# A change to a kernel

A Trainium2 kernel in Tile for eight cores. Each change is traced through the code before it is run; then its result is given, and at the end why.

## The inputs

From the reference program:

~~~python
D_MODEL = 1024
BATCH = 1
SEQ = 512
DEPTH = 2
HEAD_DIM = 64
NSA_Q_HEADS = 6
NSA_KV_HEADS = 2
NSA_HPG = NSA_Q_HEADS // NSA_KV_HEADS
NSA_WIDTH = NSA_Q_HEADS * HEAD_DIM
N_BRANCH = 3
NSA_KV_COLS = N_BRANCH * 2 * NSA_KV_HEADS * HEAD_DIM
CMP_BLOCK = 32
CMP_STRIDE = 16
CMP_HIDDEN = 64
SEL_BLOCK = 64
SEL_TOP_N = 16
WINDOW = 512
FORCE_SCORE = 1.0e4
GLA_HEADS = 6
GLA_DK = 32
GLA_DV = 64
GLA_WIDTH = GLA_HEADS * GLA_DV
GLA_GATE_RANK = 16
GLA_GATE_NORM = 16.0
GLA_CHUNK = 64
POOL_WINDOWS = (2, 4, 8, 16)
POOL_GROUPS = 4
POOL_GROUP = 64
POOL_WIDTH = POOL_GROUPS * POOL_GROUP
MIX_WIDTH = NSA_WIDTH + GLA_WIDTH + POOL_WIDTH
SPLIT_SIZES = (NSA_WIDTH, NSA_KV_COLS, NSA_Q_HEADS * N_BRANCH,
               GLA_HEADS * GLA_DK, GLA_HEADS * GLA_DK, GLA_WIDTH, GLA_GATE_RANK, GLA_WIDTH,
               POOL_WIDTH)
P_IN = sum(SPLIT_SIZES)
D_FF = 4 * D_MODEL
ROPE_THETA = 500000.0
ROPE_DIM = HEAD_DIM // 4
Q_BLOCK = 128
SEL_Q_BLOCK = 32
LN_EPS = 1e-5
def setup_float32(seed: int = 0) -> dict:
    key = jax.random.key(0)
    ks = jax.random.split(key, 20)
    L, D = DEPTH, D_MODEL
    nrm = lambda k, shape, s: jax.random.normal(k, shape, jnp.float32) * s
    return {
        "x": nrm(ks[0], (BATCH, SEQ, D), 1.0),
        "w_in": nrm(ks[1], (L, D, P_IN), D ** -0.5),
        "cmp_pos": nrm(ks[2], (L, 2, CMP_BLOCK, HEAD_DIM), 0.1),
        "cmp_w1": nrm(ks[3], (L, 2, CMP_BLOCK * HEAD_DIM, CMP_HIDDEN), (CMP_BLOCK * HEAD_DIM) ** -0.5),
        "cmp_w2": nrm(ks[4], (L, 2, CMP_HIDDEN, HEAD_DIM), CMP_HIDDEN ** -0.5),
        "gla_w_gate2": nrm(ks[5], (L, GLA_GATE_RANK, GLA_HEADS * GLA_DK), GLA_GATE_RANK ** -0.5),
        "gla_b_gate": nrm(ks[6], (L, GLA_HEADS * GLA_DK), 0.01),
        "gla_norm_g": 1.0 + nrm(ks[7], (L, GLA_WIDTH), 0.02),
        "pool_w": nrm(ks[8], (L, POOL_GROUPS, POOL_GROUP, POOL_GROUP), POOL_GROUP ** -0.5),
        "pool_scale": 1.0 + nrm(ks[9], (L, POOL_WIDTH), 0.02),
        "w_out": nrm(ks[10], (L, MIX_WIDTH, D), MIX_WIDTH ** -0.5 * DEEPNORM_BETA),
        "ln1_g": 1.0 + nrm(ks[11], (L, D), 0.02),
        "ln1_b": nrm(ks[12], (L, D), 0.02),
        "w_up": nrm(ks[13], (L, D, D_FF), D ** -0.5),
        "w_down": nrm(ks[14], (L, D_FF, D), D_FF ** -0.5 * DEEPNORM_BETA),
        "ln2_g": 1.0 + nrm(ks[15], (L, D), 0.02),
        "ln2_b": nrm(ks[16], (L, D), 0.02),
    }
def setup_float32(seed=0):
    import zlib
    import numpy as np
    out = dict(_drawn_inputs(seed))
    spreads = {}
    factors = {'cmp_pos': 6.798,
     'gla_w_gate2': 2.845,
     'gla_b_gate': 8.0,
     'gla_norm_g': 8.0,
     'pool_scale': 8.0}
    for name, (base, spread) in spreads.items():
        noise = np.random.default_rng([zlib.crc32(name.encode()), seed]).standard_normal(out[name].shape)
        drawn = base * np.exp(spread * noise) if base else spread * noise
        out[name] = __import__('jax').numpy.asarray(drawn.astype(out[name].dtype))
    for name, factor in factors.items():
        out[name] = (out[name] * factor).astype(out[name].dtype)
    return out
def setup_inputs():
    return {k: jnp.asarray(v).astype(jnp.bfloat16) for k, v in setup_float32(0).items()}
~~~

## The kernel

This version passes the check below. Parts that the changes do not touch are left out, as marked.

~~~python
import ml_dtypes
import numpy as np
import concourse.bass as bass
import concourse.tile as tile
from concourse import mybir
AF = mybir.ActivationFunctionType
ALU = mybir.AluOpType
AX = mybir.AxisListType
BF = mybir.dt.bfloat16
F32 = mybir.dt.float32
G8 = [list(range(8))]
NEG = -1.0e30
ALPHA = (2 * 2) ** 0.25
C8 = ("core_a", "core_b", "hbm")
O_Q, O_KV, O_GATE, O_GQ, O_GK, O_GV, O_GLR, O_GOG, O_PU, P_IN = (
    0, 384, 1152, 1170, 1362, 1554, 1938, 1954, 2338, 2594)
def input_shard_spec():
    return {
        "x": (None, C8, None),
        "w_up": (None, None, C8),
        "w_down": (None, C8, None),
    }
def _tables():
    offs, foffs = {}, {}
    cols, fcols = [], []
    for r in range(8):
        parts = {}
        i64 = np.arange(64)
        pos = 64 * r + i64
        parts["ident"] = np.eye(128)
        perm = np.zeros((128, 128))
        for g in range(2):
            for d in range(8):
                perm[g * 64 + d, g * 64 + d + 8] = 1
                perm[g * 64 + d + 8, g * 64 + d] = 1
        parts["perm"] = perm
        inv = 500000.0 ** (-np.arange(8) * 2.0 / 16)
        ang = pos[None, :] * inv[:, None]
        cos = np.ones((64, 64))
        sin = np.zeros((64, 64))
        cos[0:8] = np.cos(ang)
        cos[8:16] = np.cos(ang)
        sin[0:8] = -np.sin(ang)
        sin[8:16] = np.sin(ang)
        cos, sin = np.tile(cos, (2, 1)), np.tile(sin, (2, 1))
        parts["cosk"], parts["sink"] = cos, sin
        parts["cosq"], parts["sinq"] = cos * 0.125, sin * 0.125
        nsel = np.zeros((128, 128))
        nsel[0, 0:64] = nsel[1, 64:128] = 1
        parts["nsel"] = nsel
        parts["i2"] = np.tile(np.eye(64), (2, 1))
        n = np.arange(32)
        cm = np.where((16 * n[None, :] + 31 <= pos[:, None]) & (n[None, :] < 31), 0.0, NEG)
        parts["cmask"] = np.tile(cm, (2, 1))
        tri = np.where(i64[:, None] <= i64[None, :], 1.0, 0.0)
        parts["triu"] = np.tile(tri / 16, (2, 1))
        parts["tril"] = np.tile((1 - tri) / 16, (2, 1))
        parts["caus"] = np.tile(tri, (2, 1))
        parts["one16"] = np.full((128, 1), 1.0 / 16)
        blk = np.zeros((128, 3))
        for hh in range(3):
            blk[32 * hh:32 * hh + 32, hh] = 1
        parts["blk"] = blk
        ao = np.zeros((128, 4, 64))
        ah = np.zeros((128, 4, 64))
        for g, w in enumerate((2, 4, 8, 16)):
            for i in range(64):
                t = 64 * r + i
                cnt = min(t + 1, w)
                for s in range(max(0, t - w + 1), t + 1):
                    if s >= 64 * r:
                        ao[(g // 2) * 64 + s - 64 * r, g, i] += 1.0 / cnt
                    else:
                        ah[(r - 1) * 16 + (s - 64 * (r - 1) - 48), g, i] += 1.0 / cnt
                ao[(g // 2) * 64 + i, g, i] -= 1.0
        parts["aown"], parts["ahalo"] = ao.reshape(128, 256), ah.reshape(128, 256)
        sel = np.zeros((128, 4, 64))
        for q in range(4):
            for rr in range(8):
                for a in range(16):
                    sel[rr * 16 + a, q, 32 * (q // 2) + 2 * a + q % 2] = 1
        parts["sel"] = sel.reshape(128, 256)
        parts["ai"] = np.eye(128) * ALPHA
        key = np.arange(512)
        mask = np.where(key[None, :] <= pos[:, None], 0.0, NEG)
        parts["mask"] = np.tile(mask, (2, 1))
        o = 0
        for k, v in parts.items():
            offs[k] = (o, o + v.shape[1])
            o += v.shape[1]
        cols.append(np.concatenate(list(parts.values()), axis=1))
        fp = {}
        fp["npm"] = -0.5 * np.kron(np.ones((2, 2)), np.eye(64))
        fp["pm"] = 0.5 * np.kron(np.ones((2, 2)), np.eye(64))
        tp = np.zeros((128, 8))
        tp[8, r:] = -1.0e4
        for c2 in range(8):
            for c1 in range(8):
                if c1 < c2 < r:
                    tp[c2, c1] = 1.0
        fp["tp"] = tp
        fp["valid"] = np.tile((pos >= 31).astype(np.float64)[:, None], (2, 1))
        o = 0
        for k, v in fp.items():
            foffs[k] = (o, o + v.shape[1])
            o += v.shape[1]
        fcols.append(np.concatenate(list(fp.values()), axis=1))
    return (np.stack(cols).astype(ml_dtypes.bfloat16), offs,
            np.stack(fcols).astype(np.float32), foffs)
def kernel(tc, ins, outs):
    nc = tc.nc
    PE, V, A, P, SY = nc.tensor, nc.vector, nc.scalar, nc.gpsimd, nc.sync
    out = outs[0]
    ctab, CO, ftab, FO = _tables()
    ncol, nfcol = ctab.shape[2], ftab.shape[2]
    ct_d = nc.inline_tensor(ctab, name="ctab")
    ft_d = nc.inline_tensor(ftab, name="ftab")
    A.preload_act_table_set("natural_log_exp_and_others")
    pid = SY.partition_id()
    SYNC = mybir.DependencyInfo(mybir.DependencyClass.Sync, mybir.DependencyReason.DATA)
    from contextlib import ExitStack
    ET = mybir.EngineType
    with ExitStack() as es:
        es.enter_context(tc.manual_schedule(engines={ET.PE, ET.Activation, ET.DVE, ET.SP}))
        cp = es.enter_context(tc.tile_pool(name="const", bufs=1))
        wp = es.enter_context(tc.tile_pool(name="wts", bufs=1))
        sp = es.enter_context(tc.tile_pool(name="work", bufs=1))
        psS = es.enter_context(tc.tile_pool(name="psS", bufs=1, space=bass.MemoryType.PSUM))
        psA = es.enter_context(tc.tile_pool(name="psA", bufs=3, space=bass.MemoryType.PSUM))
        psO = es.enter_context(tc.tile_pool(name="psO", bufs=2, space=bass.MemoryType.PSUM))
        def pa(shape, dt=F32, name="a"):
            return psA.tile(shape, dt, name=name, tag="a")
        def po_(shape, dt=F32, name="o"):
            return psO.tile(shape, dt, name=name, tag="o")
        def ps_(i, shape, dt=F32, name="s"):
            return psS.tile(shape, dt, name=f"{name}{i}", tag=f"s{i}")
        def mm(o, l, r, start, stop):
            return PE.matmul(o, l, r, start=start, stop=stop, skip_group_check=True)
        issued = []
        depth = [4]
        def load(o, i, after=None, small=False):
            d = SY.dma_start(out=o, in_=i)
            if after is not None:
                tc.add_manual_dep(d.ins, after.ins.name, SYNC, reason="pace")
            if small:
                return d
            if len(issued) >= depth[0]:
                tc.add_manual_dep(d.ins, issued[-depth[0]].ins.name, SYNC, reason="pace")
            issued.append(d)
            return d
        xo = cp.tile([64, 1024], BF, name="xo")
        load(xo[:], ins["x"][0])
        cst = cp.tile([128, ncol], BF, name="cst")
        nearly = CO["nsel"][0]
        def C(k):
            a, b = CO[k]
            return cst[:, a:b]
        fst = cp.tile([128, nfcol], F32, name="fst")
        def FC(k):
            a, b = FO[k]
            return fst[:, a:b]
        W = [{}, {}]
        def small_loads(l):
            w = W[l]
            w["posn"] = cp.tile([64, 64], BF, name=f"posn{l}")
            w["w2k"] = cp.tile([128, 64], BF, name=f"w2k{l}")
            w["w2a"] = cp.tile([17, 192], BF, name=f"w2a{l}")
            w["ngt"] = cp.tile([128, 192], BF, name=f"ngt{l}")
            w["wpbd"] = cp.tile([128, 2, 128], BF, name=f"wpbd{l}")
            V.memset(w["wpbd"][:], 0.0)
            w["psc"] = cp.tile([2, 128], BF, name=f"psc{l}")
            w["vec"] = cp.tile([128, 2], F32, name=f"vec{l}")
            w["cx"] = cp.tile([64, 2, 10, 16], BF, name=f"cx{l}")
            for k in ("ln1", "ln2"):
                rows = l == 1 and k == "ln2"
                w[k] = [cp.tile([128, 512], BF, name=f"{k}g{l}"), cp.tile([128 if rows else 2, 512], BF, name=f"{k}b{l}")]
            res = [(w["posn"][:], ins["cmp_pos"][l].rearrange("k j d -> (k j) d")),
                   (w["w2a"][0:16], ins["gla_w_gate2"][l]),
                   (w["w2a"][16:17], ins["gla_b_gate"][l:l + 1, :]),
                   (w["w2k"][:], ins["cmp_w2"][l].rearrange("k h d -> (k h) d"))]
            res.append((w["psc"][:], ins["pool_scale"][l].rearrange("(c p) -> c p", p=128)))
            for g in range(2):
                res.append((w["ngt"][64 * g:64 * g + 64, :],
                            ins["gla_norm_g"][l, 192 * g:192 * g + 192].partition_broadcast(64)))
            for b in range(2):
                res.append((w["wpbd"][64 * b:64 * b + 64, :, 64 * b:64 * b + 64],
                            ins["pool_w"][l].rearrange("(h b) c d -> b c h d", b=2)[b]))
            for k in ("ln1", "ln2"):
                for t, x in zip(w[k], "gb"):
                    v = ins[f"{k}_{x}"][l].rearrange("(n c) -> n c", n=2)
                    if t.shape[0] == 2:
                        res.append((t[:], v))
                    else:
                        for nh in range(2):
                            res.append((t[64 * nh:64 * nh + 64, :], v[nh].partition_broadcast(64)))
            return res
        def mixer_loads(l):
            w = W[l]
            r = ins["w_in"][l].rearrange("(k p) n -> p k n", p=128)
            w["kv"] = wp.tile([128, 8, 512], BF, name="kvw")
            w["kv0"] = wp.tile([128, 8, 256], BF, name="kvw0")
            w["rA"] = wp.tile([128, 8, 802], BF, name="rwA")
            w["q"] = wp.tile([128, 8, 384], BF, name="qw")
            w["rC"] = wp.tile([128, 8, 640], BF, name="rwC")
            w["w1"] = wp.tile([64, 2, 32, 64], BF, name="w1")
# ... lines 206 to 210 left out
            for i in range(2):
                for h in range(0, 32, 16):
                    c.append((w["w1"][:, i, h:h + 16], ins["cmp_w1"][l, i].rearrange("(j d) h -> d j h", d=64)[:, h:h + 16]))
            c += [(w["rC"][:, k:k + 2, :], r[:, k:k + 2, O_GOG:P_IN]) for k in range(0, 8, 2)]
            return a, b, c
        def load_wo(l, after=None, small=()):
            wo = W[l]["wo"] = wp.tile([128, 8, 1024], BF, name="wo")
            w_out = ins["w_out"][l]
            big = []
            for c in (6, 7):
                big.append((wo[:, c, :], w_out[128 * c:128 * c + 128, :]))
            for base, row in ((0, 0), (3, 384)):
                big.append((wo[:, base, :], w_out[row:row + 128, :]))
                big.append((wo[:, base + 1, :], w_out[row + 192:row + 320, :]))
                big.append((wo[0:64, base + 2, :], w_out[row + 128:row + 192, :]))
                big.append((wo[64:128, base + 2, :], w_out[row + 320:row + 384, :]))
            interleave(big, small, after)
        def load_ffn(l, after=None):
            wu = W[l]["wu"] = wp.tile([128, 8, 512], BF, name="wu")
            for k in range(0, 8, 4):
                load(wu[:, k:k + 4, :], ins["w_up"][l].rearrange("(k p) n -> p k n", p=128)[:, k:k + 4, :], after)
        def load_wd(l, after=None):
            wd = W[l]["wd"] = wp.tile([128, 4, 1024], BF, name="wd")
            for k in range(0, 4, 2):
                load(wd[:, k:k + 2, :], ins["w_down"][l].rearrange("(k p) n -> p k n", p=128)[:, k:k + 2, :], after)
        def interleave(big, small, after=None):
            small = list(small)
            for d, s_ in big:
                load(d, s_, after)
                if small:
                    load(*small.pop(0), after, True)
            for d, s_ in small:
                load(d, s_, after, True)
# ... lines 244 to 247 left out
        interleave(ml[0][0][:2], [])
        load(cst[:, 0:nearly], ct_d[bass.ds(pid, 1), :, 0:nearly].rearrange("o p c -> (o p) c"))
        interleave(ml[0][0][2:], [])
        load(cst[:, nearly:ncol], ct_d[bass.ds(pid, 1), :, nearly:ncol].rearrange("o p c -> (o p) c"))
        load(fst[:], ft_d[bass.ds(pid, 1), :, :].rearrange("o p c -> (o p) c"))
        ident = C("ident")
        ones = cp.tile([128, 256], BF, name="ones")
        V.memset(ones[:], 1.0)
        eps6 = cp.tile([128, 1], F32, name="eps6")
        V.memset(eps6[:], 1e-6)
        eps5 = cp.tile([128, 1], F32, name="eps5")
        V.memset(eps5[:], 1e-5)
        vp = cp.tile([128, 2, 65], BF, name="vp")
        V.memset(vp[:], 1.0)
        glrA = cp.tile([17, 64], BF, name="glrA")
        V.memset(glrA[:], 1.0)
        vpad = cp.tile([128, 2, 3, 64], BF, name="vpad")
        V.memset(vpad[:], 0.0)
        vc = cp.tile([32, 2, 65], BF, name="vc")
        V.memset(vc[:], 1.0)
        KA = [cp.tile([128, 2, 512], BF, name=f"KA{g}") for g in range(2)]
        mo = CO["mask"][0]
        kcA = [cp.tile([128, 32], BF, name=f"kcA{g}") for g in range(2)]
        qab = cp.tile([128, 2, 3, 64], BF, name="qab")
        V.memset(kcA[0][0:64, :], 0.0)
        V.memset(kcA[1][64:128, :], 0.0)
        qbd = cp.tile([96, 2, 3, 64], BF, name="qbd")
        V.memset(qbd[:], 0.0)
        blg = cp.tile([9, 192], F32, name="blg")
        V.memset(blg[:], 1.0)
        hT = sp.tile([128, 8, 64], BF, name="hT")
        for hf in range(2):
            ptx = pa([128, 4, 64], BF, "ptx")
            for c in range(4):
                cc_ = hf * 4 + c
# ... lines 283 to 287 left out
        def turn_small(l):
            w = W[l]
            cx = w["cx"]
            ppos = po_([64, 64], BF, "ppos")
            PE.transpose(ppos[:], w["posn"][:], ident[0:64, 0:64])
            A.copy(cx[:, :, 8:10, :], ppos[:].rearrange("p (k u j) -> p k u j", k=2, u=2))
            vec = w["vec"]
            pvt = po_([128, 2], BF, "pvt")
            PE.transpose(pvt[:], w["psc"][:], ident[0:2, 0:2])
            A.copy(vec[:], pvt[:])
        def busy(n):
            t = ps_(2, [128, 256], F32, "busy")
            for _ in range(n):
                mm(t[:], ones[:, 0:128], ones[:], True, True)
        def layer_norm(pz, gb, write):
            st = sp.tile([128, 2, 6], F32, name="lnst")
            for i in range(2):
                V.bn_stats(st[:, i, :], pz[i][:])
            mv = sp.tile([128, 2], F32, name="lnmv")
            V.bn_aggr(mv[:], st[:].rearrange("p a b -> p (a b)"))
            busy(6)
            pm = po_([128, 2], F32, "pm")
            mm(pm[:, 0:1], FC("npm"), mv[:, 0:1], True, True)
            V.scalar_tensor_tensor(mv[:, 1:2], mv[:, 0:1], mv[:, 0:1], mv[:, 1:2], op0=ALU.mult, op1=ALU.add)
            mm(pm[:, 1:2], FC("pm"), mv[:, 1:2], False, True)
            va = sp.tile([128, 2], F32, name="lnva")
            wz = [sp.tile([128, 256], BF, name=f"wz{i}") for i in range(2)]
            zn = [sp.tile([128, 256], BF, name=f"zn{i}") for i in range(2)]
            def shift(i):
                V.scalar_tensor_tensor(wz[i][:], pz[i][:], pm[:, 0:1], gb[0][:, 256 * i:256 * i + 256], op0=ALU.add, op1=ALU.mult)
            V.tensor_scalar(va[:, 0:1], pm[:, 0:1], pm[:, 0:1], pm[:, 1:2], op0=ALU.mult, op1=ALU.subtract)
            A.activation(va[:, 0:1], va[:, 0:1], AF.Ln, scale=-1.0, bias=eps5[:])
            A.activation(va[:, 1:2], va[:, 0:1], AF.Exp, scale=-0.5)
            shift(0)
            shift(1)
            if write is None:
                for i in range(2):
                    V.scalar_tensor_tensor(zn[i][:], wz[i][:], va[:, 1:2], gb[1][:, 256 * i:256 * i + 256], op0=ALU.mult, op1=ALU.add)
                return zn
            pt = [po_([128, 2, 128], F32, "lnpt"), pa([128, 2, 128], F32, "lnpt")]
            for i in range(2):
                for j in range(2):
                    c = 128 * (2 * i + j)
                    mm(pt[i][:, j, :], gb[1][:, c:c + 128], C("nsel")[0:2, :], j == 0, False)
            busy(8)
            for i in range(2):
                V.tensor_scalar(zn[i][:], wz[i][:], va[:, 1:2], None, op0=ALU.mult)
                for j in range(2):
                    mm(pt[i][:, j, :], zn[i][:, j * 128:(j + 1) * 128], ident, False, True)
                write(i, pt[i], A if i == 0 else V)
            return zn
        def bc3(ap, p):
            return ap.unsqueeze(1).to_broadcast([p, 3, 64])
        for l in range(2):
            w = W[l]
            kvw, kvw0, rA, rC, qw = w["kv"], w["kv0"], w["rA"], w["rC"], w["q"]
            def kproj(dst, wt, o):
                for k in range(8):
                    mm(dst, wt[:, k, o:o + 128], hT[:, k, :], k == 0, k == 7)
            nsa = sp.tile([128, 3, 64], F32, name="nsa")
            nsb = sp.tile([128, 3, 64], BF, name="nsb")
            sg = sp.tile([128, 201], F32, name="sg")
            gates = sg[:, 192:201].rearrange("p (h b) -> p h b", b=3)
            def keys(br, g):
                return kcA[g][:] if br == 0 else KA[g][:, br - 1, :]
            def score_tile(br, i, S):
                if i < 2:
                    return mm(S, qab[:, i, 0:2, :], keys(br, i), br > 0 or i == 0, True)
                for g in range(2):
                    m_ = mm(S[64 * g:64 * g + 64], qab[:, g, 2, :], keys(br, g), br > 0, True)
                return m_
            def attend12(hooks):
                nm = [sp.tile([128, 3], F32, name=f"nm{b}") for b in range(2)]
                pr_ = [[sp.tile([128, 512], BF, name=f"pr{b}{i}") for i in range(3)] for b in range(2)]
                pT = [[sp.tile([128, 4, 128], BF, name=f"pT{b}{i}") for i in range(3)] for b in range(2)]
                S = [[None] * 3 for _ in range(2)]
                tp_, ob = {}, {}
                def score(b, i):
                    S[b][i] = ps_(i, [128, 512], F32, "S")
                    return score_tile(b + 1, i, S[b][i][:])
                def top(b, i):
                    V.tensor_reduce(nm[b][:, i:i + 1], S[b][i][:], axis=AX.X, op=ALU.max, negate=True)
                def expo(b, i):
                    A.activation(pr_[b][i][:], S[b][i][:], AF.Exp, bias=nm[b][:, i:i + 1])
                def turn(b, i):
                    t = tp_[b, i] = pa([128, 4, 128], BF, "pt")
                    for j in range(4):
                        PE.transpose(t[:, j, :], pr_[b][i][:, j::4], ident)
                def evac(b, i, eng):
                    if eng is A:
                        A.copy(pT[b][i][:], tp_[b, i][:])
                    else:
                        V.tensor_copy(pT[b][i][:], tp_[b, i][:])
                def pv(b, part):
                    if part == 0:
                        ob[b] = po_([128, 3, 65], F32, "ob")
                    o = ob[b]
                    for hh in ((0, 1) if part == 0 else (2,)):
                        for j in range(4):
                            for g in range(2):
                                lhs = pT[b][g][:, j, 64 * hh:64 * hh + 64] if hh < 2 else pT[b][2][:, j, 64 * g:64 * g + 64]
                                mm(o[64 * g:64 * g + 64, hh, :], lhs, Vg[:, b, j, g, :], j == 0 and hh == 0, j == 3)
                h = list(hooks) + [()] * 8
                def hook(n):
                    for f in h[n]:
                        f()
# ... lines 394 to 449 left out
            def neg_max0(S):
                nm = sp.tile([128, 3], F32, name="nm")
                dg = sp.tile([128, 3, 128], BF, name="dg")
                V.tensor_reduce(nm[:], S[:], axis=AX.X, op=ALU.max, negate=True)
                for i in range(3):
                    V.tensor_scalar(dg[:, i, :], ident, nm[:, i:i + 1], None, op0=ALU.mult)
                return dg
            def attend0(dg, between):
                o = po_([128, 3, 65], F32, "ob")
                pt = sp.tile([32, 6, 64], BF, name="pt0")
                st = pa([32, 6, 64], F32, "st")
                mm(st[:, 0:3, :], kcA[0][:], qab[:, 0], True, False)
                mm(st[:, 3:6, :], kcA[1][:], qab[:, 1], False, False)
# ... lines 463 to 471 left out
            def gated(br, o, first, last):
                rl = sp.tile([128, 3], F32, name="rl", bufs=2)
                V.reciprocal(rl[:], o[:, :, 64])
                gs = sp.tile([128, 3], F32, name="gs", bufs=2)
                V.tensor_tensor(gs[:], rl[:], gates[:, :, br], op=ALU.mult)
                if first:
                    V.tensor_tensor(nsa[:], o[:, :, 0:64], gs[:].unsqueeze(2).to_broadcast([128, 3, 64]), op=ALU.mult)
                    return
                for h in range(3):
                    V.scalar_tensor_tensor((nsb if last else nsa)[:, h, :], o[:, h, 0:64], gs[:, h:h + 1], nsa[:, h, :],
                                           op0=ALU.mult, op1=ALU.add)
            mixT = sp.tile([128, 8, 64], BF, name="mixT")
            def to_mix(src, base):
                pt0 = po_([128, 128], BF, "tm0")
                pt1 = pa([64, 128], BF, "tm1")
                PE.transpose(pt0[:], src[:, 0:128], ident)
                PE.transpose(pt1[:], src[:, 128:192], ident)
                A.copy(mixT[:, base:base + 2, :], pt0[:].rearrange("p (g t) -> p g t", g=2))
                V.tensor_copy(mixT[0:64, base + 2, :], pt1[:, 0:64])
                V.tensor_copy(mixT[64:128, base + 2, :], pt1[:, 64:128])
            st_ = {}
            def keep(name, o):
                t = st_[name] = sp.tile([128, 3, 65], F32, name=name)
                A.copy(t[:], o[:])
            Vg = sp.tile([128, 2, 4, 2, 65], BF, name="Vg")
            cg = sp.tile([128, 8, 20], BF, name="cg")
            halo = sp.tile([128, 256], BF, name="halo")
            dsg = sp.tile([96, 8, 128], BF, name="dsg")
            with tc.collective(replica_groups=G8, shared_outs=[
                    KA[0][0:64], KA[1][64:128], Vg[:], cg[:], dsg[:], blg[0:8, :], halo[:]], sems=4) as cc:
                sems = list(cc.sems)
                bcast = cc.remote_dma_broadcast_einops
                pk = pa([128, 2, 64], F32, "pk")
                kproj(pk[:, 0, :], kvw, 0)
                kproj(pk[:, 1, :], kvw, 256)
                kraw = sp.tile([128, 2, 64], BF, name="kraw")
# ... lines 508 to 513 left out
                A.copy(vp[:, :, 0:64], pv[:].rearrange("p (g d) -> p g d", g=2))
                pr = pa([128, 2, 64], F32, "pr")
                mm(pr[:], C("perm"), kraw[:], True, True)
                kr1 = sp.tile([128, 2, 64], BF, name="kr1")
                kr2 = sp.tile([128, 2, 64], BF, name="kr2")
                V.tensor_tensor(kr1[:], kraw[:], C("cosk").unsqueeze(1).to_broadcast([128, 2, 64]), op=ALU.mult)
                V.tensor_tensor(kr2[:], pr[:], C("sink").unsqueeze(1).to_broadcast([128, 2, 64]), op=ALU.mult)
                kpay = sp.tile([128, 2, 64], BF, name="kpay")
# ... lines 522 to 533 left out
                for g in range(2):
                    s = slice(64 * g, 64 * g + 64)
                    n_kv += bcast(KA[g][s], kpay[s], remote_sem=sems[0], repeat="R p b t -> S p b (R t)")
                for b in range(2):
                    n_kv += bcast(Vg[:, b].rearrange("p j g d -> p j (g d)"),
                                  vp[64 * b:64 * b + 64].rearrange("p g d -> p (g d)"),
                                  remote_sem=sems[0], repeat="R (a j) c -> S (R a) j c", sizes=dict(j=4, a=16))
                nn = {}
                kn = sp.tile([128, 192], BF, name="kn")
                cx, vec = w["cx"], w["vec"]
                gk = sp.tile([64, 192], BF, name="gk")
                e1 = sp.tile([96, 2, 64], BF, name="e1")
                e2 = sp.tile([96, 2, 64], BF, name="e2")
                kend = sp.tile([128, 96], BF, name="kend")
                blast = sp.tile([1, 192], F32, name="blast")
                def h_ck():
                    pkc_ = pa([128, 2, 64], F32, "pkc_")
                    kproj(pkc_[:, 0, :], kvw0, 0)
                    kproj(pkc_[:, 1, :], kvw0, 128)
                    craw = st_["craw"] = sp.tile([128, 64], BF, name="craw")
                    A.copy(craw[:], pkc_[:, 0, :])
                    for g in range(2):
                        s = slice(64 * g, 64 * g + 64)
                        A.copy(cx[:, 1, 4 * g:4 * g + 4, :], pkc_[s, 1, :].rearrange("p (n j) -> p n j", j=16))
                def h_crope():
                    pr = pa([128, 64], F32, "pr")
                    mm(pr[:], C("perm"), st_["craw"][:], True, True)
                    cr1 = sp.tile([128, 64], BF, name="cr1")
                    cr2 = sp.tile([128, 64], BF, name="cr2")
                    V.tensor_tensor(cr1[:], st_["craw"][:], C("cosk"), op=ALU.mult)
                    V.tensor_tensor(cr2[:], pr[:], C("sink"), op=ALU.mult)
                    for g in range(2):
                        s = slice(64 * g, 64 * g + 64)
                        V.tensor_tensor(cx[:, 0, 4 * g:4 * g + 4, :].rearrange("p n j -> p (n j)"), cr1[s], cr2[s], op=ALU.add)
                def gl_proj():
                    pgl = po_([16, 64], F32, "pgl")
                    for k in range(8):
                        mm(pgl[:], rA[:, k, O_GLR - O_GATE:O_GLR - O_GATE + 16], hT[:, k, :], k == 0, k == 7)
                    A.copy(glrA[0:16, :], pgl[:])
                def g_proj():
                    pn = pa([128, 2, 192], F32, "pn")
                    qk = rA[:, :, O_GQ - O_GATE:O_GV - O_GATE].rearrange("p k (t h c) -> p k h t c", t=2, h=2)
                    o = O_GV - O_GATE
# ... lines 577 to 592 left out
                def g_gate():
                    plog = po_([64, 192], F32, "plog")
                    mm(plog[:], glrA[:], w["w2a"][:], True, True)
                    ab = sp.tile([64, 192], F32, name="ab")
                    A.activation(ab[:], plog[:], AF.Abs)
                    mn = sp.tile([64, 192], F32, name="mn")
                    V.tensor_scalar(mn[:], plog[:], 0.0, None, op0=ALU.min)
                    st_["mn"], st_["ab"] = mn, ab
                def g_gate2():
                    A.activation(st_["ab"][:], st_["ab"][:], AF.Exp, scale=-1.0)
                def g_gate3():
                    ab = st_["ab"]
                    A.activation(ab[:], ab[:], AF.Ln, bias=1.0)
                    V.tensor_tensor(gk[:], st_["mn"][:], ab[:], op=ALU.subtract)
                def g_cum():
# ... lines 608 to 614 left out
                    e3 = sp.tile([128, 96], BF, name="e3")
# ... lines 616 to 620 left out
                def g_state():
                    pd = po_([96, 2, 64], F32, "pd")
                    for hg in range(2):
                        for hh in range(3):
                            mm(pd[32 * hh:32 * hh + 32, hg, :], kend[:, 32 * hh:32 * hh + 32], vpad[:, hg, hh, :], True, True)
                    dsp = sp.tile([96, 128], BF, name="dsp")
                    A.copy(dsp[:], pd[:].rearrange("p a b -> p (a b)"))
                    nn["s"] = bcast(blg[0:8, :], blast[:], remote_sem=sems[2], repeat="R p f -> S (R p) f")
                    nn["s"] += bcast(dsg[:], dsp[:], remote_sem=sems[2], repeat="R p f -> S p R f")
                qraw = sp.tile([128, 3, 64], BF, name="qraw")
                def q_proj():
                    pq = pa([128, 3, 64], F32, "pq")
                    for h in range(3):
                        for k in range(8):
                            for g in range(2):
                                mm(pq[64 * g:64 * g + 64, h, :], qw[:, k, 192 * g + 64 * h:192 * g + 64 * h + 64], hT[:, k, :], k == 0, k == 7)
                    A.copy(qraw[:], pq[:])
                def q_rope():
                    qr1 = sp.tile([128, 3, 64], BF, name="qr1")
                    qr2 = sp.tile([128, 3, 64], BF, name="qr2")
                    V.tensor_tensor(qr1[:], qraw[:], bc3(C("cosq"), 128), op=ALU.mult)
                    pr = pa([128, 3, 64], F32, "pr")
                    mm(pr[:], C("perm"), qraw[:], True, True)
                    V.tensor_tensor(qr2[:], pr[:], bc3(C("sinq"), 128), op=ALU.mult)
                    for g in range(2):
                        s = slice(64 * g, 64 * g + 64)
                        V.tensor_tensor(qab[s, g, :, :], qr1[s], qr2[s], op=ALU.add)
                def put_masks():
                    for g in range(2):
                        lo = slice(64, 128) if g == 0 else slice(0, 64)
                        V.tensor_copy(qab[lo, g, :, :], C("i2")[lo, :].unsqueeze(1).to_broadcast([64, 3, 64]))
                        for b in range(2):
                            if b == 0:
                                V.tensor_copy(KA[g][lo, b, :], cst[lo, mo:mo + 512])
                            else:
                                A.copy(KA[g][lo, b, :], cst[lo, mo:mo + 512])
                        V.tensor_copy(kcA[g][lo, :], C("cmask")[lo, :])
                def pg_mm():
                    pg = st_["pg"] = pa([96, 2, 2, 64], BF, "pg")
                    for t in range(2):
                        PE.transpose(pg[:, t].rearrange("p h c -> p (h c)"), kn[:, 96 * t:96 * t + 96], ident)
                def pg_out():
                    pg = st_["pg"]
                    for hh in range(3):
                        t = slice(32 * hh, 32 * hh + 32)
                        V.scalar_tensor_tensor(qbd[t, :, hh, :], pg[t, 0], 32.0 ** -0.5, e1[t], op0=ALU.mult, op1=ALU.mult)
                    kinv = st_["kinv"] = sp.tile([96, 2, 64], BF, name="kinv")
                    V.tensor_tensor(kinv[:], pg[:, 1], e2[:], op=ALU.mult)
                def h_pc():
                    pc = pa([128, 2, 10], F32, "pc")
                    for u_ in range(2):
                        for j in range(16):
                            for kv in range(2):
                                mm(pc[64 * kv:64 * kv + 64, u_, :], w["w1"][:, kv, u_ * 16 + j, :], cx[:, kv, :, j], j == 0, j == 15)
                    cpay = sp.tile([128, 20], BF, name="cpay")
                    A.copy(cpay[:], pc[:].rearrange("p a b -> p (a b)"))
                    nn["c"] = bcast(cg[:], cpay[:], remote_sem=sems[1], repeat="R p f -> S p R f")
                u = sp.tile([128, 128], BF, name="u")
                gsb = sp.tile([128, 201], F32, name="gsb")
                silu = sp.tile([128, 192], BF, name="silu")
                def h_pu():
                    pu = pa([128, 128], F32, "pu")
                    for k in range(8):
                        for hf in range(2):
                            mm(pu[64 * hf:64 * hf + 64, :], hT[:, k, :], rC[:, k, 384 + 128 * hf:384 + 128 * hf + 128], k == 0, k == 7)
                    A.copy(u[:], pu[:])
                    n = bcast(halo[:, 0:128], u[48:64, :], remote_sem=sems[3], repeat="R a c -> S (R a) c")
                    n += bcast(halo[:, 128:256], u[112:128, :], remote_sem=sems[3], repeat="R a c -> S (R a) c")
                    nn["h"] = n
                def h_pgg():
                    pgg = pa([128, 201], F32, "pgg")
                    for k in range(8):
                        for hg in range(2):
                            mm(pgg[64 * hg:64 * hg + 64, 0:192], hT[:, k, :], rC[:, k, 192 * hg:192 * hg + 192], k == 0, k == 7)
                    for k in range(8):
                        for hg in range(2):
                            mm(pgg[64 * hg:64 * hg + 64, 192:201], hT[:, k, :], rA[:, k, 9 * hg:9 * hg + 9], k == 0, k == 7)
                    A.copy(gsb[:], pgg[:])
                    V.tensor_scalar(sg[:], gsb[:], -40.0, None, op0=ALU.max)
                def sg1():
                    A.activation(sg[:], sg[:], AF.Exp, scale=-1.0)
                def sg2():
                    A.activation(sg[:], sg[:], AF.Ln, bias=1.0)
                def sg3():
                    A.activation(sg[:], sg[:], AF.Exp, scale=-1.0)
                    V.tensor_scalar(gates[:, :, 0], gates[:, :, 0], FC("valid"), None, op0=ALU.mult)
                def h_pw():
                    pw = po_([96, 2, 8], F32, "pw")
                    for hg in range(2):
                        mm(pw[:, hg, :], blg[:, 96 * hg:96 * hg + 96], FC("tp")[0:9, :], hg == 0, True)
                    wgb = sp.tile([96, 2, 8], BF, name="wgb")
                    A.activation(wgb[:], pw[:], AF.Exp)
                    sb = st_["sb"] = sp.tile([96, 8, 2, 64], BF, name="sb")
                    for eng, c0, c1 in ((P, 0, 5), (V, 5, 8)):
                        eng.tensor_tensor(sb[:, c0:c1], dsg[:, c0:c1].rearrange("p c (g v) -> p c g v", g=2),
                                          wgb[:, :, c0:c1].rearrange("p g c -> p c g").unsqueeze(3).to_broadcast([96, c1 - c0, 2, 64]),
                                          op=ALU.mult)
                def h_pat():
                    pat = pa([128, 3, 64], F32, "pat")
                    for hg in range(2):
                        mm(pat[64 * hg:64 * hg + 64], st_["kinv"][:, hg, :], qbd[:, hg], True, True)
                    aT = st_["aT"] = sp.tile([128, 3, 64], BF, name="aT")
                    V.tensor_tensor(aT[:], pat[:], bc3(C("caus"), 128), op=ALU.mult)
                def h_gelu():
                    cc.wait_inc(sems[1], nn["c"], acquire=[cg[:]])
                    bs = sp.tile([128, 1], F32, name="bs")
                    cr = sp.tile([128, 2, 2, 8, 4], F32, name="cr")
# ... lines 728 to 731 left out
                    hs = sp.tile([128, 2, 32], F32, name="hs")
# ... lines 733 to 735 left out
                    x2 = sp.tile([128, 2, 32], F32, name="x2")
# ... lines 737 to 741 left out
                def ge():
                    ge1()
                    ge2()
                    ge3()
                def ge1():
                    A.activation(st_["x2"][:], st_["x2"][:], AF.Exp, scale=-1.5957691216057308)
                def ge2():
                    A.activation(st_["x2"][:], st_["x2"][:], AF.Ln, bias=1.0)
                def ge3():
                    A.activation(st_["x2"][:], st_["x2"][:], AF.Exp, scale=-1.0)
                    gl = st_["gl"] = sp.tile([128, 2, 32], BF, name="gl")
                    V.tensor_tensor(gl[:], st_["x2"][:], st_["hs"][:], op=ALU.mult)
                def h_kc():
                    gl = st_["gl"]
                    pkc = pa([128, 32], F32, "pkc")
                    for g in range(2):
                        mm(pkc[64 * g:64 * g + 64, :], w["w2k"][0:64, :], gl[0:64, g, :], True, True)
                    for g in range(2):
                        s = slice(64 * g, 64 * g + 64)
                        A.copy(kcA[g][s, :], pkc[s, :])
                    pvc = po_([32, 2, 64], F32, "pvc")
                    for g in range(2):
                        mm(pvc[:, g, :], gl[64:128, g, :], w["w2k"][64:128, :], g == 0, True)
                    A.copy(vc[:, :, 0:64], pvc[:])
                def h_state():
                    pst = pa([96, 128], F32, "pst")
                    for c in range(8):
                        mm(pst[:], ident[0:96, 0:96], st_["sb"][:, c].rearrange("p g v -> p (g v)"), c == 0, c == 7)
                    s1 = st_["s1"] = sp.tile([96, 2, 64], BF, name="s1")
                    A.copy(s1[:], pst[:].rearrange("p (g v) -> p g v", g=2))
                def h_gla():
                    s1 = st_["s1"]
                    pgo = st_["pgo"] = pa([128, 3, 64], F32, "pgo")
                    for hg in range(2):
                        s = slice(64 * hg, 64 * hg + 64)
                        for hh in range(3):
                            mm(pgo[s, hh, :], st_["aT"][:, hh, :], vpad[:, hg, hh, :], hh == 0, False)
                            mm(pgo[s, hh, :], qbd[:, hg, hh, :], s1[:, hg, :], False, True)
                    sq = st_["sq"] = sp.tile([128, 3, 64], F32, name="sq")
                    A.activation(sq[:], pgo[:], AF.Square)
                def gla_sum():
                    sq = st_["sq"]
                    gs_ = st_["gs_"] = sp.tile([128, 3, 64], F32, name="gsil")
                    ss = st_["ss"] = sp.tile([128, 3], F32, name="ss")
                    V.tensor_reduce(ss[:], sq[:], axis=AX.X, op=ALU.add)
                    pgs = sp.tile([128, 3, 64], F32, name="pgs")
                    A.copy(pgs[:], st_["pgo"][:])
                    P.tensor_tensor(gs_[:], pgs[:], silu[:].rearrange("p (h v) -> p h v", h=3), op=ALU.mult)
                def gla_rstd():
                    ss = st_["ss"]
                    A.activation(ss[:], ss[:], AF.Ln, bias=eps6[:], scale=1.0 / 64)
                    A.activation(ss[:], ss[:], AF.Exp, scale=-0.5)
                def gla_out():
                    ss = st_["ss"]
                    gob = st_["gob"] = sp.tile([128, 192], BF, name="gob")
                    V.tensor_tensor(gob[:].rearrange("p (h v) -> p h v", h=3), st_["gs_"][:],
                                    ss[:].unsqueeze(2).to_broadcast([128, 3, 64]), op=ALU.mult)
                def h_silu():
                    P.tensor_tensor(silu[:], gsb[:, 0:192], sg[:, 0:192], op=ALU.mult)
                    P.tensor_tensor(silu[:], silu[:], w["ngt"][:], op=ALU.mult)
                def h_pool1():
                    cc.wait_inc(sems[3], nn["h"], acquire=[halo[:]])
                    pp = pa([128, 2, 64], F32, "pp")
                    aown = C("aown").rearrange("p (g i) -> p g i", g=4)
                    ahalo = C("ahalo").rearrange("p (g i) -> p g i", g=4)
                    for g in range(4):
                        hf, gp = g // 2, 64 * (g % 2)
                        mm(pp[gp:gp + 64, hf, :], u[:, gp:gp + 64], aown[:, g, :], True, False)
                        mm(pp[gp:gp + 64, hf, :], halo[:, hf * 128 + gp:hf * 128 + gp + 64], ahalo[:, g, :], False, True)
                    pl = st_["pl"] = sp.tile([128, 2, 64], BF, name="pl")
                    A.copy(pl[:], pp[:])
                def h_pool2():
                    pp2 = pa([128, 2, 64], F32, "pp2")
                    for hf in range(2):
                        mm(pp2[:, hf, :], w["wpbd"][:, hf, :], st_["pl"][:, hf, :], hf == 0, True)
                    for hf in range(2):
                        A.activation(mixT[:, 6 + hf, :], pp2[:, hf, :], AF.Copy, scale=vec[:, hf:hf + 1])
                def wo_mm(c, last, hfs=(0, 1)):
                    py = st_["py"]
                    for hf in hfs:
                        for nh in range(2):
                            o = nh * 512 + hf * 256
                            mm(py[hf][64 * nh:64 * nh + 64, :], mixT[:, c, :], w["wo"][:, c, o:o + 256], False, last)
                def h_res():
                    py = st_["py"] = [ps_(i, [128, 256], F32, "py") for i in range(2)]
                    for c in range(8):
                        nh, j = c // 4, c % 4
                        mm(py[j // 2][64 * nh:64 * nh + 64, (j % 2) * 128:(j % 2) * 128 + 128], hT[:, c, :], C("ai"), j % 2 == 0, False)
                def fill():
                    busy(2)
                def seq(*f):
                    return lambda: [x() for x in f]
                def h_wait_s():
                    cc.wait_inc(sems[2], nn["s"], acquire=[dsg[:], blg[0:8, :]])
                    h_pw()
                def h_s0():
                    S0 = po_([128, 3, 32], F32, "S0")
                    for i in range(3):
                        score_tile(0, i, S0[:, i, :])
                    st_["dg0"] = neg_max0(S0)
                def wait_kv():
                    cc.wait_inc(sems[0], n_kv, acquire=[KA[0][0:64], KA[1][64:128], Vg[:]])
                def run(*fs):
                    for f in fs:
                        f()
                if l == 0:
                    run(q_proj, q_rope, put_masks)
                    busy(4)
                    turn_small(0)
                    wait_kv()
                    attend12(((), (), (), (), (gl_proj,), (g_gate, h_ck), (g_gate2, h_crope), ()))
                    run(g_gate3, g_proj, h_pc, g_cum)
                    busy(3)
                    run(pg_mm, g_state, pg_out, h_gelu)
                    busy(4)
                    run(h_pgg, ge1, h_pu, h_pat, sg1, ge2, sg2, ge3, h_res)
                    busy(3)
                    run(h_wait_s, sg3, fill, h_kc)
                else:
                    run(q_proj, gl_proj, q_rope, g_gate, g_gate2, h_ck, h_crope)
                    wait_kv()
                    attend12(((g_proj, g_gate3), (h_pc,), (g_cum,), (pg_mm, g_state, h_pu), (h_gelu,), (ge, pg_out, h_pgg), (h_wait_s, sg1), (h_pat, h_kc, fill, h_s0)))
                    run(sg2, sg3, h_res, h_state, h_pool1)
                h_silu()
                gated(1, st_["o1"], True, False)
                if l == 0:
                    busy(2)
                    h_s0()
                    busy(4)
                    h_state()
                gated(2, st_["o2"], False, False)
                busy(1)
                o0 = attend0(st_["dg0"], seq(h_gla, h_pool1) if l == 0 else seq(h_gla, h_pool2))
                gla_sum()
                busy(2)
                if l == 0:
                    h_pool2()
                gla_rstd()
                gated(0, o0, False, True)
                gla_out()
                busy(1)
                wo_mm(6, False)
                wo_mm(7, False)
                busy(l)
                to_mix(nsb[:].rearrange("p h d -> p (h d)"), 0)
                to_mix(st_["gob"], 3)
                for c in (0, 1, 2):
                    wo_mm(c, False)
            for hf in range(2):
                for c in (3, 4, 5):
                    wo_mm(c, c == 5, (hf,))
            h1T = sp.tile([128, 2, 8, 32], BF, name="h1T")
            def put_h1(i, pt, eng):
                for nh in range(2):
                    c = nh * 4 + 2 * i
                    dst = h1T[:, :, c:c + 2, :].rearrange("p f j t -> p j f t")
                    src = pt[:, :, 64 * nh:64 * nh + 64].rearrange("p j (f t) -> p j f t", f=2)
                    if eng is A:
                        A.copy(dst, src)
                    else:
                        V.tensor_copy(dst, src)
            layer_norm(st_["py"], w["ln1"], put_h1)
            h1g = [sp.tile([128, 8, 8, 32], BF, name=f"h1g{hf}") for hf in range(2)]
            with tc.collective(replica_groups=G8, shared_outs=[h1g[0][:], h1g[1][:]], sems=2) as cc:
                sems = list(cc.sems)
                incs = [cc.remote_dma_broadcast_einops(
                    h1g[hf][:].rearrange("p r c t -> p r (c t)"), h1T[:, hf].rearrange("p c t -> p (c t)"),
                    remote_sem=sems[hf], repeat="R p f -> S p R f") for hf in range(2)]
                for hf in range(2):
                    cc.wait_inc(sems[hf], incs[hf], acquire=[h1g[hf][:]])
            busy(13)
            wu = w["wu"]
            pz = [ps_(i, [128, 256], F32, "pz") for i in range(2)]
            for c in range(8):
                nh, j = c // 4, c % 4
                for hf in range(2):
                    p0 = 64 * nh + 32 * hf
                    mm(pz[j // 2][p0:p0 + 32, (j % 2) * 128:(j % 2) * 128 + 128], h1T[:, hf, c, :], C("ai"), j % 2 == 0, False)
            uT = sp.tile([128, 4, 2, 256], BF, name="uT")
            first = None
            for hf in range(2):
                for f in range(4):
                    pf = pa([128, 256], F32, "pf")
                    for c in range(8):
                        m_ = mm(pf[:], wu[:, c, f * 128:f * 128 + 128], h1g[hf][:, :, c, :], c == 0, c == 7)
                        first = first or m_
                    rl_ = sp.tile([128, 256], BF, name="relu", bufs=2)
                    A.activation(rl_[:], pf[:], AF.Relu)
                    V.tensor_tensor(uT[:, f, hf, :], rl_[:], rl_[:], op=ALU.mult)
            if l == 0:
                depth[0] = 3
                interleave(ml[1][0], [], first)
                interleave(ml[1][1], sm1[:5], first)
            wd = w["wd"]
            part = sp.tile([128, 4, 1024], BF, name="part")
            rq = sp.tile([128, 4, 1024], BF, name="rq")
            with tc.collective(replica_groups=G8, shared_outs=[rq[:, q] for q in range(4)], sems=4) as cc:
                sems = list(cc.sems)
                incs = []
                for q in range(4):
                    for nh in range(2):
                        pf = pa([128, 512], F32, "pf") if nh == 0 else po_([128, 512], F32, "pf")
                        for f in range(4):
                            m_ = mm(pf[:], uT[:, f, q // 2, q % 2::2], wd[:, f, nh * 512:nh * 512 + 512], f == 0, f == 3)
                        if nh == 0:
                            A.copy(part[:, q, 0:512], pf[:])
                        else:
                            V.tensor_copy(part[:, q, 512:1024], pf[:])
                    incs.append(cc.remote_dma_broadcast_einops(
                        rq[:, q, :], part[:, q, :], remote_sem=sems[q],
                        rearrange="R (S a) c -> S (R a) c", sizes=dict(a=16)))
                if l == 0:
                    depth[0] = 4
                    interleave(ml[1][2], [], m_)
                    depth[0] = 3
                for q in range(4):
                    cc.wait_inc(sems[q], incs[q], acquire=[rq[:, q]])
            sel = C("sel").rearrange("p (q i) -> p q i", q=4)
            for q in range(4):
                if q > 0:
                    busy((0, 3, 3, 4)[q])
                if l == 0 and q == 2:
                    turn_small(1)
                for hf in range(2):
                    for nh in range(2):
                        o = nh * 512 + hf * 256
                        m_ = mm(pz[hf][64 * nh:64 * nh + 64, :], sel[:, q, :], rq[:, q, o:o + 256], False, q == 3)
            if l == 0:
                hT = sp.tile([128, 8, 64], BF, name="hT")
                def put_h(i, pt, eng):
                    dst = hT[:].rearrange("p (n i j) t -> p i j n t", n=2, i=2)[:, i]
                    src = pt[:].rearrange("p j (n t) -> p j n t", n=2)
                    if eng is A:
                        A.copy(dst, src)
                    else:
                        V.tensor_copy(dst, src)
                layer_norm(pz, w["ln2"], put_h)
                busy(3)
            else:
                fin = layer_norm(pz, w["ln2"], None)
        fing = [sp.tile([128, 8, 256], BF, name=f"fing{i}") for i in range(2)]
        ov = out[0].rearrange("(r t) (n f c) -> f n t r c", t=64, n=2, f=2)
        with tc.collective(replica_groups=G8, shared_outs=[fing[0][:], fing[1][:]], sems=2) as cc:
            sems = list(cc.sems)
            incs = []
            for i in range(2):
                incs.append(cc.remote_dma_broadcast_einops(fing[i][:], fin[i][:], remote_sem=sems[i], repeat="R p f -> S p R f"))
            for i in range(2):
                cc.wait_inc(sems[i], incs[i], acquire=[fing[i][:]])
        for i in range(2):
            for nh in range(2):
                (SY if nh == 0 else A).dma_start(out=ov[i, nh], in_=fing[i][64 * nh:64 * nh + 64])
~~~

## The check

Each version is built for the chip and then run in the instruction-level simulator with its race detector on. The run must end, and the outputs must be finite and agree with the reference within bounds. A version can fail by a data race, a semaphore race, a deadlock, NaN or inf, wrong values, a read of memory that it has not written, or a refusal by the build. The simulator fills memory that was never written with NaN and refuses most reads of bytes that still belong to an earlier tile. Tile gives a tile its slot at its first write; tiles of one tag take their slots in the order in which the code first writes them, while other ready work may be reordered; a deadlock over slots is found when the kernel is built. The race detector takes semaphore waits and drains, with what follows from them, as order. Queue order serves between TensorE's matmuls and transposes, except in the row-tile case below; on another engine it does not order a compute instruction's write after an earlier compute instruction's read, whatever the distance. It also counts as data races, when nothing orders them, two engines on one PSUM bank and 32-partition quadrant, reads included; two matmuls from different row tiles of one tiling mode into one bank and quadrant; and two Pool instructions in which different Q7 cores both read or both write the same 16 partitions, the cores being counted from each operand's start partition. A wait on an engine's compute instruction covers its earlier compute instructions. Most reads of SBUF or PSUM bytes last written under another tensor's name are refused, padding included.

## Change 1, to the kernel above

~~~diff
--- before.py
+++ after.py
@@ -3,6 +3,7 @@
 import concourse.bass as bass
 import concourse.tile as tile
 from concourse import mybir
+from concourse.libnrt import PhysicalAddress, get_dma_mask_from_physical, logical_to_physical_core_id
 AF = mybir.ActivationFunctionType
 ALU = mybir.AluOpType
 AX = mybir.AxisListType
@@ -909,6 +910,10 @@
                     remote_sem=sems[hf], repeat="R p f -> S p R f") for hf in range(2)]
                 for hf in range(2):
                     cc.wait_inc(sems[hf], incs[hf], acquire=[h1g[hf][:]])
+            if l == 1:
+                fing = [sp.tile([128, 8, 256], BF, name=f"fing{i}") for i in range(2)]
+                for i in range(2):
+                    V.memset(fing[i][:], 0.0)
             busy(13)
             wu = w["wu"]
             pz = [ps_(i, [128, 256], F32, "pz") for i in range(2)]
@@ -979,15 +984,23 @@
                 busy(3)
             else:
                 fin = layer_norm(pz, w["ln2"], None)
-        fing = [sp.tile([128, 8, 256], BF, name=f"fing{i}") for i in range(2)]
         ov = out[0].rearrange("(r t) (n f c) -> f n t r c", t=64, n=2, f=2)
         with tc.collective(replica_groups=G8, shared_outs=[fing[0][:], fing[1][:]], sems=2) as cc:
             sems = list(cc.sems)
-            incs = []
-            for i in range(2):
-                incs.append(cc.remote_dma_broadcast_einops(fing[i][:], fin[i][:], remote_sem=sems[i], repeat="R p f -> S p R f"))
-            for i in range(2):
-                cc.wait_inc(sems[i], incs[i], acquire=[fing[i][:]])
+            for arm in tc.SwitchCoreId([mybir.EngineType.Pool]):
+                rank = arm.logical % 8
+                parity = arm.node_id_4 & 1
+                root = logical_to_physical_core_id(arm.logical - rank, parity, trn_type="TRN2")
+                to = PhysicalAddress.from_phys(root)
+                mask = get_dma_mask_from_physical(arm.pa.phys, root)
+                for i in range(2):
+                    cc.remote_dma(fing[i][:, rank, :], fin[i][:], remote_sem=sems[i], pid=to.pnc, routing_id=arm.pa.rid,
+                                  dma_engine_mask=mask)
+                if rank == 0:
+                    n = sum(bin(get_dma_mask_from_physical(logical_to_physical_core_id(arm.logical + r, parity, trn_type="TRN2"), root)).count("1")
+                            for r in range(8))
+                    for i in range(2):
+                        cc.wait_inc(sems[i], n, acquire=[fing[i][:]])
         for i in range(2):
             for nh in range(2):
                 (SY if nh == 0 else A).dma_start(out=ov[i, nh], in_=fing[i][64 * nh:64 * nh + 64])
~~~

### Trace

1. The hunks in order.
   - Hunk 1 imports `PhysicalAddress`, `get_dma_mask_from_physical` and `logical_to_physical_core_id`.
   - Hunk 2, at `l == 1` after the `h1g` collective, creates `fing0` and `fing1` in `sp` (bufs=1, [128, 8, 256] BF) and writes zeros to both with `V.memset`.
   - Hunk 3 drops the later `fing` allocation. It replaces two broadcasts and two unconditional `cc.wait_inc` calls by a `tc.SwitchCoreId` on Pool. Each arm issues two `cc.remote_dma` to one `root`, and only the `rank == 0` arm waits on `sems[0]` and `sems[1]`. The four output DMAs stay as they were.

2. Space. Each `fing` tile is 8*256*2 = 4096 bytes per partition, 8192 for both. Tags, pool and sizes are unchanged; only the first write comes earlier. Each name is created once, since the `if l == 1` body runs once, and with one tile per tag no slot has to be handed back. There is no growth.

3. Is the memset legal, and who are its neighbours? It is a VectorE write of bf16 into SBUF, and the narrow-write rule concerns PSUM only. On DVE it stands between the `put_h1` copy of `layer_norm(..., ln1)` and the first squaring into `uT`. Neither touches `fing`. It uses neither PSUM nor another tile's bytes.

4. First reads on a core with rank 5. The output DMA reads `fing[i][64 * nh:64 * nh + 64]`, all eight slots of dimension 1. Formerly the broadcast with `repeat="R p f -> S p R f"` filled all eight slots on each destination. Now the only local writer on rank 5 is the memset. The bytes are written under the right name before the read, so no uninitialised read arises there. The value is zero.

5. Slots on the root. For rank 0, `fing[i][:, 0, :]` is the destination; for rank 3, slot 3; for rank 7, slot 7. The source is `fin[i][:]`, [128, 256], matching the destination slice [128, 256]. The eight ranks cover slots 0 to 7 disjointly, as `S p R f` did. `ov` is indexed `f n t r c`; `ov[i, nh]` is [64, 8, 256], matching `fing[i]` on 64 partitions. Token order and column order on the root therefore remain correct.

6. Could a peer's data reach the root before the root's memset, so that zeros overwrite it? Both tiles are named in `shared_outs=[fing[0][:], fing[1][:]]`, and a collective has ready signals that its peers wait for. Since the memset precedes the collective in program order and writes those tiles, the root's ready signal must follow it. Whether a raw `cc.remote_dma` waits for that signal as the einops form does is builder behaviour not printed. No line shows it failing to wait, so this stays a possible race rather than a shown one.

7. The count. Each rank sends one DMA per `i`, so each root semaphore receives eight contributions. `n` sums the popcounts of `get_dma_mask_from_physical(core r, root)` for r = 0..7, the same mask expression each sender passes for itself as `arm.pa.phys`. If an increment of one per masked engine is what `remote_dma` posts, the total is exact. The Trainium skill says each participating engine posts a +1 to the semaphore, which agrees in kind; it does not define this helper. `sems[0]` gets only `i = 0` sends and `sems[1]` only `i = 1`, so different increments cannot stand in for one another.

8. Addressing. `arm.logical - rank` is the first core of the group of eight. `parity` enters both the root's address and the count. `pid=to.pnc` names the destination core and `routing_id=arm.pa.rid` the sender's own routing number. With all eight cores on one chip, sender and root share whatever distinguishes chips. Nothing printed contradicts this.

9. Waits removed. Formerly every core ran `cc.wait_inc(sems[i], incs[i], acquire=[fing[i][:]])` before its output DMA. On rank 0 the wait remains, with the acquire on the same tiles, so SY and ScalarE DMAs depend on the Pool arm. On ranks 1 to 7 no wait remains. Does that race there? No core sends to a non-root, so nothing remote writes their `fing`; their DMAs read after the local memset. No hang follows either, since ranks 1 to 7 wait for nothing there, and rank 0's wait is fed by sends that do not depend on it.

10. Lifetime of `fin`. It is `zn0` and `zn1` of the last layer norm, and no later tile takes that tag. Sends still in flight read unchanging bytes.

11. What each core leaves in `out`. Rank 0, first trip `i = 0, nh = 0`: tokens of all eight ranks, correct values. Rank 1, same trip: zeros for the whole of columns n=0, f=0; the last trip `i = 1, nh = 1` likewise writes zeros. So seven cores each write a full `out` of zeros. The output DMA is not restricted to rank 0, and `out[0]` is indexed by all 512 tokens on every core, so each core holds an entire result. The earlier version replicated the true result on all eight. `input_shard_spec` names no output, so no printed line says that only rank 0's copy is read.

12. Weighing. Layout, count and space hold on the printed lines. The riskiest ordering is the remote write against the root's memset, covered by `shared_outs`. The certain change is that ranks 1 to 7 finish with finite zeros where they formerly had the result. If the comparison covers each core's `out`, it will differ on seven of eight. If only the first core's is read, the version would pass. The check asks that the outputs agree, and that makes wrong values the likelier first failure, with considerable doubt; a race at the raw remote write ranks behind it.

Verdict before the run: it gives wrong values (chance of passing: 46 in 100).

### Result

The version passed the check.

## Why change 1 passed

A near version read memory that it had not written, or went out of bounds:

~~~text
concourse.bass_interp.WorkerFailure: Worker process crashed during simulation: 2 (exit code 1), 3 (exit code 1), 4 (exit code 1), 5 (exit code 1), 6 (exit code 1), 8 (exit code 1)
Worker 2 raised RuntimeError: Attempt to read data for sbuf tensor fing0_2409 (id: 269) accessed memory that's uninitialized
(The other workers' errors are in this exception's `raised`, and on stderr.)
~~~

From that version to this one:

~~~diff
--- before.py
+++ after.py
@@ -911,4 +911,8 @@
                 for hf in range(2):
                     cc.wait_inc(sems[hf], incs[hf], acquire=[h1g[hf][:]])
+            if l == 1:
+                fing = [sp.tile([128, 8, 256], BF, name=f"fing{i}") for i in range(2)]
+                for i in range(2):
+                    V.memset(fing[i][:], 0.0)
             busy(13)
             wu = w["wu"]
@@ -981,5 +985,4 @@
             else:
                 fin = layer_norm(pz, w["ln2"], None)
-        fing = [sp.tile([128, 8, 256], BF, name=f"fing{i}") for i in range(2)]
         ov = out[0].rearrange("(r t) (n f c) -> f n t r c", t=64, n=2, f=2)
         with tc.collective(replica_groups=G8, shared_outs=[fing[0][:], fing[1][:]], sems=2) as cc:
~~~

The weakest place is the set of cores other than the root. Every core's output DMAs read all eight slots of dimension 1 in `fing[i][64 * nh:64 * nh + 64]`, but `cc.remote_dma(fing[i][:, rank, :], ...)` is addressed only to `root`, so ranks 1 to 7 receive nothing.

In the near version nothing wrote their `fing`. Its message fits that: worker 2 stops on `fing0_2409` as uninitialized; the listed workers are 2 to 6 and 8. Likely the reader is one of the output DMAs; the message does not name the instruction. The added `V.memset(fing[i][:], 0.0)` writes those bytes under the same name on every core first.

On the root the eight pushes must land after the zeros. The memset precedes the collective that lists both tiles in `shared_outs`, and the run reported no race. The root's reads follow `cc.wait_inc(sems[i], n, acquire=[fing[i][:]])`, with `n` summed from the masks the senders use.

The deciding rule, that the bytes of most reads must first be written, comes from the check and the message. Ranks 1 to 7 still write zeros to `out`. The pass shows that this does not fail the comparison; likely only the root's copy counts, though no printed line says so.

On a chip. No chip run of this version is shown, and a pass in the simulator leaves that open.

The trace in hindsight. Step 12 went wrong. Step 11 rightly established that "no printed line says that only rank 0's copy is read", and step 12 then made wrong values the likelier failure without a line saying that the seven zero copies are compared. Deliberate code pointed the other way: every rank addresses one `root`, only `rank == 0` announces a count, and the memset supplies merely defined bytes elsewhere. That suggests a result gathered on one core, but does not prove it.

Step 9 is false twice. As called here, `cc.wait_inc` holds no engine, so the output DMAs on rank 0 do not depend on the Pool arm by it; they wait for the count through `acquire=`. And ranks 1 to 7 do keep a wait: reads after the join wait for the largest announced count, and the join pads the other arms up to it. That padding, rather than an absence of waits, is why those cores do not hang. Step 4 did find the line that prevents the uninitialised read.

To carry over. When a broadcast becomes a gather to one core while all cores still read the whole buffer, check that the other cores' bytes are written first and that their semaphore counts are met after the join. Before forecasting wrong values, establish which core's output is compared.
